# A change to a kernel

A Trainium2 kernel in raw Bass. Each change is traced through the code before it is run; then its result is given, and at the end why.

## The inputs

From the reference program:

~~~python
D_MODEL = 1024
BATCH = 1
SEQ = 512
DEPTH = 1
PLE_DIM = 256
MLA_HEADS = 4
QK_NOPE_DIM = 128
QK_ROPE_DIM = 64
QK_HEAD_DIM = QK_NOPE_DIM + QK_ROPE_DIM
V_HEAD_DIM = 128
Q_LORA_RANK = 256
KV_LORA_RANK = 128
ROPE_THETA = 10000.0
MLA_WIDTH = MLA_HEADS * V_HEAD_DIM
Q_BLOCK = 128
MLSTM_HEADS = 4
MLSTM_HEAD_DIM = 128
MLSTM_WIDTH = MLSTM_HEADS * MLSTM_HEAD_DIM
CONV_WIDTH = 4
CHUNK = 64
D_MIX = MLA_WIDTH + MLSTM_WIDTH
IN_SIZES = (Q_LORA_RANK, KV_LORA_RANK, QK_ROPE_DIM, MLSTM_WIDTH, MLSTM_WIDTH, MLSTM_WIDTH, MLSTM_WIDTH, MLSTM_HEADS, MLSTM_HEADS)
D_IN = sum(IN_SIZES)
D_FF = ((8 * D_MODEL + 3 * 256 - 1) // (3 * 256)) * 256
EPS = 1e-6
DIFF_HEADS = 4
DIFF_HEAD_DIM = 64
DIFF_WIDTH = DIFF_HEADS * 2 * DIFF_HEAD_DIM
FOX_HEADS = 8
FOX_HEAD_DIM = 64
FOX_WIDTH = FOX_HEADS * FOX_HEAD_DIM
MIX_WIDTH = DIFF_WIDTH + FOX_WIDTH
IN_COLS = 3 * DIFF_WIDTH + 3 * FOX_WIDTH + FOX_HEADS
D_FF_2 = 4 * D_MODEL
N_BUCKETS = 32
MAX_DISTANCE = 128
NEG = -1e30
def setup_inputs(seed=0):
    out = dict(first_inputs(seed))
    for name, value in second_inputs(seed + 1).items():
        if name != "x":
            out[name + "_2"] = value
    return out
def setup_inputs(seed=0):
    import zlib
    import numpy as np
    out = dict(_drawn_inputs(seed))
    spreads = {}
    factors = {'q_norm': 4.841,
     'kv_norm': 2.756,
     'conv_b': 14.835,
     'gate_bias_i': 200.0,
     'b_f_2': 48.032,
     'lam_q1_2': 200.0,
     'lam_k1_2': 4.229,
     'lam_q2_2': 120.336,
     'lam_k2_2': 21.592,
     'subln_g_2': 2.743,
     'mlstm_norm': 5.226}
    for name, (base, spread) in spreads.items():
        noise = np.random.default_rng([zlib.crc32(name.encode()), seed]).standard_normal(out[name].shape)
        drawn = base * np.exp(spread * noise) if base else spread * noise
        out[name] = __import__('jax').numpy.asarray(drawn.astype(out[name].dtype))
    for name, factor in factors.items():
        out[name] = (out[name] * factor).astype(out[name].dtype)
    return out
~~~

## The kernel

This version passes the check below. Parts that the changes do not touch are left out, as marked.

~~~python
import math
from contextlib import ExitStack
import numpy as np
import concourse.bass as bass
from concourse import mybir
F32 = mybir.dt.float32
F32R = mybir.dt.float32r
I32 = mybir.dt.int32
ALU = mybir.AluOpType
ACT = mybir.ActivationFunctionType
AXIS_X = mybir.AxisListType.X
P = 128
# ... lines 13 to 15 left out
KD = D // P
EPS = 1e-6
NEG = -1e30
Q_RANK, KV_RANK, ROPE, NOPE, MLA_V, MLA_H = 256, 128, 64, 128, 128, 4
ML_H, ML_D, ML_W, TAPS = 4, 128, 512, 4
FF1 = 2816
KF1 = FF1 // P
PLE = 256
C_KV, C_ROPE = Q_RANK, Q_RANK + KV_RANK
C_MQ = C_ROPE + ROPE
C_MK, C_MV, C_MO, C_MI = (C_MQ + n * ML_W for n in (1, 2, 3, 4))
C_MF = C_MI + ML_H
MLA_SCALE = float(np.float32((NOPE + ROPE) ** -0.5))
ML_SCALE = float(np.float32(ML_D ** -0.5))
# ... lines 30 to 37 left out
BUCKETS, MAX_DISTANCE = 32, 128
BIAS_W = 2 * P
DOWN = 2.0 ** -32
CLAMP = 2.0 ** 58
OVERFLOWS = 2.0 ** 28.5
SMALLEST = 2.0 ** -50
# ... lines 44 to 52 stand in the diff
          ("up_0_rest", HALF2 - 4), ("down_0", 2 * KD), ("up_1", HALF2), ("down_1", 2 * KD)]
GROUP = 4
SLAB0, NSLABS = {}, 0
for _name, _n in PHASES:
    SLAB0[_name] = NSLABS
    NSLABS += _n
SLAB0["glu"], SLAB0["up_0"] = SLAB0["glu_rest"] - GROUP, SLAB0["up_0_rest"] - GROUP
OUT1 = [SLAB0["out1"] + n for n in range(KD)]
# ... lines 61 to 63 left out
def out_slot(slabs, m):
    return slabs[m] % 2
def used_by(slabs, m):
    return slabs[m] + 1
# ... lines 68 to 81 left out
for _n, (_name, _t, _a) in enumerate(NORMS):
# ... lines 83 to 99 left out
H0 = {"attn_post": 0, "attn_post_b": KD, "ffn_post": 2 * KD, "ple": 3 * KD, "post_2": 4 * KD, "post_2_b": 5 * KD, "mlp_post_2": 6 * KD}
U0 = [0, KD, 3 * KD, 4 * KD, 5 * KD]
SPLITS = ([f"mv{t}" for t in range(ST)] + ["kpe0", "kpe1"] + CONV[0:2] + ["cq0", "cq1", "ckv"] + CONV[2:]
          + ["qpe0"] + [f"v{t}" for t in range(ST)] + ["kn0", "qn0", "kn1", "qn1", "qpe1", "kn2", "kn3", "qn2", "qn3"] + ["p0", "p1"]
          + ["dq0", "dk0"] + [f"bias{h}" for h in range(4)] + [f"dv{t}" for t in range(ST)]
          + ["dq1", "dk1", "dq2", "dk2", "dq3", "dk3", "fq0", "fk0", "fq1", "fk1"]
          + ["ncum"] + [f"fv{t}" for t in range(ST)] + ["fq2", "fk2", "fq3", "fk3"])
SPLIT_NO = {name: n for n, name in enumerate(SPLITS)}
# ... lines 108 to 116 left out
            return a, v
        v -= HEADS[a] * ST
def halves(key, *steps):
    return {step: (key, n * KD // 2, (n + 1) * KD // 2) for n, step in enumerate(steps)}
def quarters(key, first):
# ... lines 122 to 128 stand in the diff
                  for key in EXPANDED}
EXPANSION_BLOCK = {"qpe0": 0, "qpe1": 2, "v0": 4, "v1": 4, "v2": 4, "v3": 4, "kn0": 0, "kn1": 1, "kn2": 2, "kn3": 3, "qn0": 4, "qn1": 6,
# ... lines 131 to 145 stand in the diff
def fill_begun(a, step):
    f = FILLS[a].get(step)
    return f[0] if f and f[1] == 0 else None
def fill_ended(a, step):
    f = FILLS[a].get(step)
    return f[0] if f and f[2] == (KD // 2 if f[0][:2] == "oa" else KD) else None
PROJECTED = ["dq0", "dk0", "dq1", "dk1", "dq2", "dk2", "dq3", "dk3", "fq0", "fk0", "fq1", "fk1", "fq2", "fk2", "fq3", "fk3"]
# ... lines 153 to 189 left out
    return slice(j * HALF, (j + 1) * HALF)
def operand_tiles(key):
    h = int(key[2])
    return (df_tiles(h) if key[0] == "d" else FX_TILES[h])[key[1]]
def low_tiles(key):
# ... lines 195 to 201 stand in the diff
def at(n, it, per):
    return it * per + n
def at_head(a, step, lag):
    first = 0
    for other in PASSES[a] if a in PASSES else PASSES["first"]:
# ... lines 207 to 213 left out
def plan_psum(sem):
    uses, freed = {}, {}
    def use(key, bank, full, free, turns=1, step=0):
        uses[key] = (bank, freed.get(bank), full)
        freed[bank] = (free[0], free[1] + (turns - 1) * step)
    def slab(name, n=0):
        return (sem.slab_used, SLAB0[name] + n + 1)
# ... lines 221 to 224 left out
        use(("stat", name), bank_of, (sem.stat_ready, n + 1), (sem.root_done, n + 1))
        use(("spread", name), bank_of, (sem.spread_ready, n + 1), (used, value))
    def fill(key):
        own = SECOND_FILL_BANK if key in SECOND_FILLS else STAT_BANK
        if key[:2] == "oa":
# ... lines 230 to 235 stand in the diff
            n = EXPANDED.index(key)
            filled = slab(EXPANSION_SLAB[key]) if key in LAST_EXPANSION else (sem.expanded, sum(k not in LAST_EXPANSION for k in EXPANDED[:n + 1]))
            use(key, own, filled, (sem.rope_read, 2 + int(key[3])) if key[:3] == "qpe" else split(key))
        elif key == "mlstat":
            use(("stat", "ml"), STAT_BANK, (sem.stat_ready, NORM_NO["ml"] + 1), (sem.ml_mean, 1))
        elif key[:6] == "mlnorm":
            h = int(key[6])
            filled = (sem.spread_ready, NORM_NO["ml"] + 1) if h == ML_H - 1 else (sem.ml_spread, h + 1)
            use(("spread", f"ml{h}"), own, filled, (sem.head_normed, h + 1))
        else:
            use(key, own, slab(key), (sem.projected, PROJECTED.index(key) + 1))
    def attention(g):
        for step in range(units_of(g) + LAG_TAIL[g]):
            if fill_begun(g, step) and fill_begun(g, step) not in SECOND_FILLS:
# ... lines 250 to 264 left out
    def second_fills(g):
        for step in range(units_of(g) + LAG_TAIL[g]):
            if fill_begun(g, step) in SECOND_FILLS:
                fill(fill_begun(g, step))
    for t in range(ST):
        use(f"mv{t}", t, slab("mv", 3), split(f"mv{t}"))
    stat("attn_pre", sem.rstd_copied, 1)
    use("rg", 4, slab("rg"), (sem.rope_read, 1))
    use("lambda", 6, (sem.lambda_ready, 1), (sem.lambda_exp, 1))
    for n, name in enumerate(("cq0", "cq1", "ckv")):
        use(name, (5, 6, 0)[n], slab(name), (sem.rank_copied, n + 1))
    for n, name in enumerate(DENSE):
# ... lines 277 to 279 left out
        taken = (sem.gate_in, int(name[2]) + 1) if name[1] == "o" else (sem.conv_in, CONV.index(name) + 1)
        use(name, (1, 2, 3, 5, 6, 0, 1, 2, 3, 0, 6, 5)[n], slab(name), taken)
# ... lines 282 to 285 left out
    for m in range(KD - 2):
        use(("out1", m, 0), 1 + m % 2, (sem.slab_used, used_by(OUT1, m)), (sem.out_copied, m + 1))
    for m in (KD - 2, KD - 1):
        use(("out1", m, 0), 1 + m % 2, (sem.part_done, m - KD + 3), (sem.out_copied, m + 1))
    for m in (KD - 2, KD - 1):
        use(("out1", m, 1), 4 + m % 2, (sem.slab_used, used_by(OUT1, m)), (sem.out_copied, m + 3))
# ... lines 292 to 300 left out
    for i in range(4):
        use(("glu", i), (5, 6, 2, 3)[i], (sem.slab_used, SLAB0["glu"] + i + 1), glu_free(i), KF1 // 2, 2)
    for i in range(2):
        use(("down1", i), i, (sem.slab_used, SLAB0["down1"] + 3 * i + 3), (sem.out_copied, KD + 2 + i + 1), 4, 2)
    stat("ffn_post", sem.y_scaled, Y0["ffn_post"] + KD)
    for n in range(KD):
        use(f"proj{n}", (2, 3, 4, 5, 6, 0, 1, 2)[n], (sem.slab_used, SLAB0["proj"] + n // 4 + 1), (sem.proj_done, n + 1))
    for m in range(KD):
        use(("ple", m), (3, 4, 5, 6, 0, 1, 3, 4)[m], (sem.slab_used, SLAB0["ple"] + max(GROUP, m + 1)), (sem.ple_sigmoid, m + 1))
    stat("pre_2", sem.rstd_copied, 3)
    for n, name in enumerate(("dq0", "dk0", "dq1")):
        use(name, (5, 6, 4)[n], slab(name), (sem.projected, n + 1))
    for t in range(ST):
        use(f"dv{t}", t, slab("dv", 3), split(f"dv{t}"))
# ... lines 315 to 317 left out
    for t in range(ST):
        use(f"fv{t}", (2, 6, 3, 4)[t], slab("fv", 3), split(f"fv{t}"))
# ... lines 320 to 352 left out
class Semaphores:
    def __init__(self, new):
        self.slab_hi = new("slab_hi")
        self.slab_lo = new("slab_lo")
# ... lines 357 to 394 left out
        self.out_gate = new("out_gate")
        self.gate_in = new("gate_in")
# ... lines 397 to 468 left out
def build(nc, xT, pT_in, pos_in, cols_in, square_in, onehot_in, relb_in, stream, out):
    scratch = nc.dram_tensor("bias_rows", [DF_H, S], F32, kind="Internal").ap()
    decay_rows = nc.dram_tensor("decay_rows", [ML_H, S], F32, kind="Internal").ap()
    with ExitStack() as ctx:
        def sb(name, shape, dt):
            return ctx.enter_context(nc.sbuf_tensor(name, shape, dt))
# ... lines 475 to 511 left out
        sem = Semaphores(lambda name: ctx.enter_context(nc.semaphore(name)))
# ... lines 513 to 521 left out
        def full(eng, key, it=0, step=0):
# ... lines 523 to 579 left out
        def _(sp):
# ... lines 581 to 596 left out
            def twice(h):
                sp.wait_ge(sem.operand_lo, SPLIT_NO[f"dk{h}"] + 1)
                for j in range(2):
                    own, other = head_rows(j), head_rows(1 - j)
                    for tile in (df_tiles(h)["k"][j], df_tiles(h)["low"][j]):
                        sp.dma_start(arena[other, tile].bitcast(F32), arena[own, tile].bitcast(F32)).then_inc(key_twice[h], 16)
            def fox_query(p):
                sp.wait_ge(sem.operand_hi, SPLIT_NO[f"fq{p}"] + 1)
                for j in range(2):
                    own = head_rows(j)
                    sp.dma_start(arena[own, FX_TILES[p]["one"][j]].bitcast(F32), arena[own, FX_TILES[p]["q"][j]].bitcast(F32)).then_inc(fox_query_set[p], 16)
            def fox_key(p):
                sp.wait_ge(sem.operand_hi, SPLIT_NO[f"fk{p}"] + 1)
                for j in range(2):
                    own, other = head_rows(j), head_rows(1 - j)
                    sp.dma_start(arena[other, FX_TILES[p]["k"][j]].bitcast(F32), arena[own, FX_TILES[p]["k"][j]].bitcast(F32)).then_inc(fox_key_set[p], 16)
# ... lines 613 to 659 left out
        def _(pool):
# ... lines 661 to 688 left out
            for h in GATE_TANH.values():
                pool.wait_ge(sem.out_tanh, h - 1)
                nc.gpsimd.tensor_scalar(t(MO + h), t(MO + h), 1.0, 0.5, ALU.add, ALU.mult).then_inc(sem.out_gate, 1)
            pool.wait_ge(sem.hidden_scaled, KF1)
# ... lines 693 to 713 left out
        def _(pe):
# ... lines 715 to 723 left out
            def slab(n, slot, blk, width=P):
                return [w[:, slot, blk * P:blk * P + width] for w in (w_hi, w_lo)]
# ... lines 726 to 1022 left out
            def out1(m, c, part_, between=None):
# ... lines 1024 to 1026 left out
                for k in range(KD // 2 if begun else KD):
# ... lines 1028 to 1030 left out
                    last = three(o[:, part_], slab(0, out_slot(OUT1, m), k), pair(MIX_HI + k, MIX_LO + k, cols_=part_), k == 0 and not begun, k == last_k)
# ... lines 1032 to 1039 left out
            for m in range(KD - 2):
                out1(m, 0, slice(0, S)).then_inc(sem.slab_used, 1)
            for m in (KD - 2, KD - 1):
                out1(m, 0, EARLY).then_inc(sem.part_done, 1)
            out1(KD - 2, 1, LATE, at_place(3, stat, "attn_post")).then_inc(sem.slab_used, 1)
            out1(KD - 1, 1, LATE, at_place(0, spread, "attn_post")).then_inc(sem.slab_used, 1)
# ... lines 1046 to 1053 left out
            def glu(it):
                for i in range(4):
# ... lines 1056 to 1059 left out
                    for k in range(KD):
                        last = three(o[:, :], slab(0, slot, k), u(k), k == 0, k == KD - 1)
# ... lines 1062 to 1068 left out
            with pe.Fori(3, KF1 // 2) as it:
                glu(it)
            def down1(it):
                for i in range(2):
                    o = None
                    for n in range(3):
                        slot = arrived("down1", 3 * i + n, it, 6)
                        if n == 0:
                            key = ("down1", i)
# ... lines 1078 to 1080 left out
                        for k in range(SLAB * n, min(SLAB * n + SLAB, KF1)):
                            if first_turn(it) and i == 0:
                                pe.wait_ge(sem.hidden_lo, k + 1)
                            last = three(o[:, :], slab(0, slot, k % SLAB), pair(k, KF1 + k), k == 0, k == KF1 - 1)
                        last.then_inc(sem.slab_used, 1)
            down1(0)
            with pe.Fori(1, KD // 2) as it:
                down1(it)
            pe.wait_ge(sem.operand_lo, SPLIT_NO["p1"] + 1)
            for n in range(2):
                slot = arrived("proj", n)
                for m in range(4):
                    last = features(f"proj{4 * n + m}", slot, 2 * m, [u(6), u(7)])
# ... lines 1094 to 1098 left out
            group([("ple", m) for m in range(GROUP)], "ple", 2)
            for m in range(GROUP, KD):
                features(("ple", m), arrived("ple", m), 0, [gate_u(k) for k in range(KD)]).then_inc(sem.slab_used, 1)
            def first_projection(key, fresh, places):
                slot, o = arrived(key), claim(key)
                for k in range(KD):
                    if fresh:
                        u_ready(3, k)
                    last = three(o[:, :], slab(0, slot, k), u(k), k == 0, k == KD - 1)
# ... lines 1108 to 1115 left out
            def df_score(n, h, i):
# ... lines 1117 to 1123 left out
                for j in range(2):
                    o = claim(("score", "df", n, j))
                    queries = arena[:, df_tiles(h)["q"][j], i * P:w]
                    pe.matmul(o[:, 0:w], queries, arena[:, df_tiles(h)["k"][j], 0:w], start=True, stop=False)
                    pe.matmul(o[:, 0:w], queries, arena[:, df_tiles(h)["low"][j], 0:w], start=False, stop=False)
# ... lines 1129 to 1138 left out
            for n in range(KD // 2):
                slot = arrived("fv", n)
                for k in (2 * n, 2 * n + 1):
                    for i in range(ST):
                        o = claim(f"fv{i}") if k == 0 else bank[uses[f"fv{i}"][0]]
                        x = [part_[:, k, i * P:(i + 1) * P] for part_ in (u_hi, u_lo)]
                        last = three(o[:, :], x, slab(0, slot, (k % 2) * ST, S), k == 0, k == KD - 1)
# ... lines 1146 to 1150 left out
            def fx_score(n, h, i):
# ... lines 1152 to 1160 left out
                for queries, keys in (("q", "k"), ("one", "low")):
                    pe.matmul(o[:, 0:w], arena[:, FX_TILES[p][queries][j], i * P:w], arena[:, FX_TILES[p][keys][j], 0:w],
                              start=queries == "q", stop=False)
                pe.matmul(o[:, i * P:w], ident_r, mask_r, start=False, stop=True).then_inc(sem.score_ready, 1)
            attention("fx", {"fx": fx_score}, {"fx": lambda h, j: [fx_values(j)[:, h * P + n * FX_D:h * P + (n + 1) * FX_D] for n in range(2)]}, fx_fill)
            def ob(m, c, part_, between=None):
# ... lines 1167 to 1169 left out
                for k in range(KD // 2):
                    if (m, c) == (0, 0):
                        pe.wait_ge(sem.mix_lo, FX_SPLIT[2 * k + 1] + 1)
                    last = three(o[:, part_], slab(0, out_slot(OUT2B, m // 2), m % 2 * (KD // 2) + k), pair(MIX_HI + 4 + k, MIX_LO + 4 + k, cols_=part_), k == 0, k == KD // 2 - 1)
# ... lines 1174 to 1192 left out
            for half in range(2):
                first_loop = 0 if half else GROUP // 2
                peeled = 1 if half else 3 * GROUP // 2
                def up(it, half=half, first_loop=first_loop):
                    for i in range(2):
# ... lines 1198 to 1203 left out
                        for k in range(KD):
                            last = three(o[:, :], slab(0, slot, k), u(k), k == 0, k == KD - 1)
# ... lines 1206 to 1214 left out
                def down(it, tiles_=range(2), half=half):
                    for i in tiles_:
                        o = None
                        for n in range(2):
# ... lines 1219 to 1225 left out
                            for k in range(SLAB * n, SLAB * n + SLAB):
                                if first_turn(it) and i == 0:
                                    pe.wait_ge(sem.hidden_lo, KF1 + half * HALF2 + k + 1)
                                last = three(o[:, :], slab(0, slot, k % SLAB), pair(k, HALF2 + k), k == 0, k == HALF2 - 1)
# ... lines 1230 to 1235 left out
            for c, part_ in enumerate(PARTS):
                o = claim(("last", c))
                for k in range(HALF2):
# ... lines 1239 to 1241 left out
                    last = three(o[:, part_], slab(0, slot, k % SLAB), pair(k, HALF2 + k, cols_=part_), k == 0, k == HALF2 - 1)
# ... lines 1243 to 1257 left out
        def _(act):
            def slab_hi(s, it=0, step=0):
                s += 1
                if isinstance(it, int) and at(s, it, step) >= NSLABS:
                    return
                act.wait_ge(slab_loaded[s % 2], at((s // 2 + 1) * 16, it, step // 2 * 16))
                if s >= 2:
                    act.wait_ge(sem.slab_used, at(s - 1, it, step))
                nc.scalar.activation(w_hi[:, s % 2], raw[:, s % 2], ACT.Copy).then_inc(sem.slab_hi, 1)
            def out_hi(slabs, m):
                slab_hi(slabs[m] - 1)
# ... lines 1269 to 1273 left out
            def stacked_hi(name, pair_, src, scale=1.0):
                for j in range(2):
                    own = head_rows(j)
                    ins = nc.scalar.activation(arena[own, pair_[j]], src[own, :], ACT.Copy, scale=scale)
                ins.then_inc(sem.operand_hi, 1)
            def root(name, width, eps="eps"):
                i = token_tiles(name)
                own = slice(i[0], i[-1] + 1)
                o = full(act, ("stat", name))
                sums = o[:, i[0] * P::P] if name == "mlp_post_2_b" else o[:, own]
                nc.scalar.activation(roots[:, RSTD0[name], own], sums, ACT.Sqrt, scale=1.0 / width, bias=col(eps)).then_inc(sem.root_done, 1)
# ... lines 1285 to 1309 left out
            def pre_hi_by_parts(r, name, norm, gain, between, begun=0):
                for c, part_ in enumerate(PARTS):
# ... lines 1312 to 1401 left out
            slab_hi(SLAB0[DENSE[0]])
            rank_square(2)
            def convolved(n):
                h, keys = n // 2, n % 2
                acc = conv_tile(n)
                act.wait_ge(sem.conv_done, n + 1)
                nc.scalar.activation(acc, acc, ACT.Silu).then_inc(sem.conv_silu, 1)
                act.wait_ge(sem.conv_silu, n + 1)
                operand_hi(CONV[n], ar((KH if keys else QH) + h), acc, ML_SCALE if keys else 1.0)
            def out_gates(*heads):
                for h in heads:
# ... lines 1413 to 1420 stand in the diff
                if name[1] == "o":
                    continue
                if name == "mq2":
                    out_gates(0, 1)
                n = CONV.index(name)
# ... lines 1426 to 1439 left out
                if n == 2:
                    for k, name in enumerate(("cq0", "cq1", "ckv")):
# ... lines 1442 to 1476 left out
            def first_head(step):
                if step in ROTARY_SPLIT:
                    n = ROTARY_SPLIT[step]
                    act.wait_ge(sem.rope_added, 2 + n)
                    stacked_hi(f"qpe{n}", A_QPE[2 * n:2 * n + 2], t(TMP), MLA_SCALE)
                if step in GATE_TANH:
                    h = GATE_TANH[step]
                    act.wait_ge(sem.gate_in, h + 1)
# ... lines 1485 to 1491 left out
            def first_convert(step):
                if step in FIRST_CONVERT:
                    slab_hi(SLAB0[FIRST_CONVERT[step]])
# ... lines 1495 to 1497 left out
            def copy_and_square(name, norm, slabs, it):
                for i in range(2):
                    for n in range(slabs):
                        slab_hi(SLAB0[name] + slabs * i + n, it, 2 * slabs)
                    o = full(act, (name, i), it, 2 * slabs)
# ... lines 1503 to 1508 left out
            def out1(m, c, part_):
                o = full(act, ("out1", m, c))
# ... lines 1511 to 1514 left out
            for m in range(KD - 2):
                out_hi(OUT1, m + 2)
                out1(m, 0, slice(0, S))
                if m + 1 < GROUP:
                    aside_hi(FIRST["glu"][m + 1])
            for m in (KD - 2, KD - 1):
                out1(m, 0, EARLY)
            root("attn_post", D)
            out1(KD - 2, 1, LATE)
            part_hi("attn_post", "ffn_pre_norm", 0, 0)
            out1(KD - 1, 1, LATE)
# ... lines 1526 to 1551 left out
            with act.Fori(3, KF1 // 2) as it:
                glu(it)
            nc.scalar.activation(root_table[:, :], col("one"), ACT.Sqrt)
            copy_and_square("down1", "ffn_post", 3, 0)
# ... lines 1556 to 1558 left out
            with act.Fori(1, KD // 2) as it:
                copy_and_square("down1", "ffn_post", 3, it)
            slab_hi(SLAB0["proj"])
# ... lines 1562 to 1565 left out
            def keep_projection(*tiles_):
                for n in tiles_:
                    act.wait_ge(sem.y_scaled, Y0["ffn_post"] + n + 1)
                    nc.scalar.activation(t(n), full(act, f"proj{n}")[:, :], ACT.Copy).then_inc(sem.proj_done, 1)
            gate_hi(0)
            slab_hi(SLAB0["proj"] + 1)
# ... lines 1572 to 1575 left out
            slab_hi(SLAB0["ple"])
# ... lines 1577 to 1579 left out
            slab_hi(SLAB0["ple"] + 1)
# ... lines 1581 to 1584 left out
            slab_hi(SLAB0["ple"] + 2)
            gate_hi(7)
            slab_hi(SLAB0["ple"] + 3)
            def next_hi(k):
                act.wait_ge(sem.h_done, H0["ple"] + k + 1)
                nc.scalar.activation(u_hi[:, k], h_sb[:, k], ACT.Copy, scale=col("ln_attn_pre_2", k)).then_inc(sem.u_hi, 1)
                nc.scalar.activation(t(k), h_sb[:, k], ACT.Square).then_inc(sem.sq_done, 1)
            def gate(m):
                o = full(act, ("ple", m))
                if m >= 2:
                    act.wait_ge(sem.h_done, H0["ple"] + m - 1)
# ... lines 1596 to 1598 left out
            slab_hi(SLAB0["ple"] + 4)
# ... lines 1600 to 1603 left out
            slab_hi(SLAB0["ple"] + 5)
# ... lines 1605 to 1607 left out
            slab_hi(SLAB0["ple"] + 6)
# ... lines 1609 to 1611 left out
            slab_hi(SLAB0["ple"] + 7)
# ... lines 1613 to 1674 left out
            def fx_head(step):
                h = at_head("fx", step, LAG_HEAD["fx"])
                if h == FX_H - 1:
                    own = fx_split_rows(h)
                    nc.scalar.activation(arena[own, MIX_HI + 4 + h // 2], full(act, ("ctx", "fx", h))[head_rows(0), :], ACT.Copy).then_inc(sem.mix_hi, 1)
# ... lines 1680 to 1683 left out
                if h in FX_SPLIT:
                    own = fx_split_rows(h)
                    act.wait_ge(sem.ctx_summed, h + 1)
                    nc.scalar.activation(arena[own, MIX_HI + 4 + h // 2], tiles[own, MO + h // 2], ACT.Copy).then_inc(sem.mix_hi, 1)
# ... lines 1688 to 1727 left out
            for half in range(2):
                first = KF1 + half * HALF2
# ... lines 1730 to 1762 left out
            for c, (name, part_) in enumerate((("mlp_post_2", EARLY), ("mlp_post_2_b", LATE))):
# ... lines 1764 to 1771 left out
        def _(dve):
# ... lines 1773 to 1785 left out
            def slab_lo(s, it=0, step=0):
                s += 1
                if isinstance(it, int) and at(s, it, step) >= NSLABS:
                    return
                dve.wait_ge(sem.slab_hi, at(s + 1, it, step))
                low(w_lo[:, s % 2], raw[:, s % 2], w_hi[:, s % 2]).then_inc(sem.slab_lo, 1)
            def out_lo(slabs, m):
                slab_lo(slabs[m] - 1)
# ... lines 1794 to 1799 left out
            def stacked_lo(name, hi, lo, src, scale, swap):
                dve.wait_ge(sem.operand_hi, SPLIT_NO[name] + 1)
                for j in range(2):
                    own = head_rows(j)
                    ins = low(arena[head_rows(1 - j) if swap else own, lo[j]], src[own, :], arena[own, hi[j]], scale)
# ... lines 1805 to 1828 left out
            def inverse_root(name):
                n = RSTD0[name]
                dve.wait_ge(sem.root_done, NORM_NO[name] + 1)
                if name not in ("ml", "df"):
                    i = token_tiles(name)
                    own = slice(i[0], i[-1] + 1)
                    nc.vector.reciprocal(rstds[:, n, own], roots[:, n, own]).then_inc(sem.rstd_done, 1)
# ... lines 1836 to 1879 left out
            def post_norm_by_parts(name, gain, r, pre_gain, between):
                for c, part_ in enumerate(PARTS):
                    own = name + "_b" * c
                    factor = rstd(own)
# ... lines 1884 to 1887 left out
                    def scaled(k):
                        if k >= 2:
                            dve.wait_ge(sem.h_done, H0[own] + k - 1)
                        stt(tiles[:, TMP + k % 2, part_], tiles[:, k, part_], col(gain, k), factor[:, part_], ALU.mult, ALU.mult).then_inc(sem.y_scaled, 1)
                    def added(k):
                        dve.wait_ge(sem.y_scaled, Y0[own] + k + 1)
# ... lines 1894 to 1981 left out
            def rotary_angles():
# ... lines 1983 to 1994 left out
                bound = float(np.float32(3.1415925))
# ... lines 1996 to 2049 left out
            slab_lo(SLAB0[DENSE[0]])
# ... lines 2051 to 2053 left out
            def convolved(n):
                h, keys = n // 2, n % 2
                dve.wait_ge(sem.conv_silu, n + 1)
                operand_lo(CONV[n], ar((KL if keys else QL) + h), conv_tile(n), ar((KH if keys else QH) + h), ML_SCALE if keys else 1.0)
# ... lines 2058 to 2062 left out
                stt(early[:, RANK_RAW[2]], early[:, RANK_RAW[2]], col("kv_norm"), factor[:, :], ALU.mult, ALU.mult).then_inc(sem.rank_scaled, 1)
            def out_gate(h):
                tt(t(MO + h), full(dve, f"mo{h}")[:, :], t(RSTD), ALU.mult).then_inc(sem.gate_in, 1)
            def near_bias():
                dve.wait_ge(sem.bias_row, 1)
                nc.vector.tensor_scalar(bias_rows[:, 0:BIAS_W], bias_rows[:, 0:BIAS_W], bias_rows[:, S - 1:S], None, ALU.subtract)
                nc.vector.memset(bias_rows[:, BIAS_W:S - 1], NEG).then_inc(sem.bias_near, 1)
            for i, name in enumerate(DENSE):
                if name[1] == "o":
# ... lines 2072 to 2079 stand in the diff
                acc, o = conv_tile(n), conv_input(n)
                z = full(dve, CONV[n])
                if n >= 2:
                    dve.wait_ge(sem.conv_done, n - 1)
                tt(o, z[:, :], t(RSTD), ALU.mult).then_inc(sem.conv_in, 1)
                slab_lo(SLAB0[name] + 1)
# ... lines 2086 to 2094 left out
                if n:
                    convolved(n - 1)
                if n == 7:
                    convolved(7)
                if n == 1:
                    ranks_scaled()
                elif n == 2:
                    for k, name in enumerate(("cq0", "cq1", "ckv")):
                        operand_lo(name, ar(RANK_LOW[k]), early[:, RANK_RAW[k]], ar(RANK[k]))
            dve.wait_ge(sem.gate_cols_done, 1)
            def qpe_taken(key):
                n, swapped = divmod(int(key[3]), 2)
                if not swapped:
                    dve.wait_ge(sem.operand_lo, SPLIT_NO["qpe0" if n else "kpe1"] + 1)
                tt(t(TMP + swapped), full(dve, key)[:, :], early[:, SIN if swapped else COS], ALU.mult).then_inc(sem.rope_read, 1)
                if swapped:
# ... lines 2111 to 2117 stand in the diff
                    stt(every, full(dve, ("stat", "ml"))[:, 0:ML_H * ST], 1.0 / ML_D, guard, ALU.mult, ALU.add).then_inc(sem.ml_mean, 1)
                    inverse_root("ml")
                elif key[:6] == "mlnorm":
                    ml_normed(int(key[6]))
            def first_split(key):
# ... lines 2123 to 2161 left out
            def first_contexts(step):
                h = at_head("ml", step, LAG_HEAD["ml"])
                if h is not None:
                    dve.wait_ge(sem.sq_done, SQ0["ml"] + h + 1)
                    dve.wait_ge(sem.out_gate, h + 1)
# ... lines 2167 to 2169 left out
            def first_head(step):
                if step == ML_STAT - 3:
                    ml_guard()
                if step - 1 in ROTARY_SPLIT:
                    n = ROTARY_SPLIT[step - 1]
                    both = A_QPE[2 * n:2 * n + 2]
                    stacked_lo(f"qpe{n}", both, both, t(TMP), MLA_SCALE, swap=True)
# ... lines 2177 to 2182 left out
            def first_convert(step):
                if step - 1 in FIRST_CONVERT:
                    slab_lo(SLAB0[FIRST_CONVERT[step - 1]])
# ... lines 2186 to 2189 left out
            def sum_squares(name, norm, slabs, it):
                for i in range(2):
                    for n in range(slabs):
                        slab_lo(SLAB0[name] + slabs * i + n, it, 2 * slabs)
# ... lines 2194 to 2218 left out
            def glu(it):
                for i in range(4):
# ... lines 2221 to 2233 left out
                    else:
# ... lines 2235 to 2238 left out
                        hidden(m, m, KF1, 0, it)
# ... lines 2240 to 2243 left out
            with dve.Fori(3, KF1 // 2) as it:
                glu(it)
            clear_sum("ffn_post")
            sum_squares("down1", "ffn_post", 3, 0)
            for k in range(2):
                operand_lo(f"p{k}", u_lo[:, 6 + k], t(TMP + k), u_hi[:, 6 + k])
            with dve.Fori(1, KD // 2 - 1) as it:
                sum_squares("down1", "ffn_post", 3, it)
            sum_squares("down1", "ffn_post", 3, KD // 2 - 1)
            slab_lo(SLAB0["proj"])
            inverse_root("ffn_post")
            def then_ple(k):
                if k == 1:
                    slab_lo(SLAB0["proj"] + 1)
                dve.wait_ge(sem.u_hi, U0[2] + k + 1)
                low(arena[:, KD + k], h_sb[:, k], arena[:, k]).then_inc(sem.u_lo, 1)
                if k in (2, 4, 6, 7):
                    slab_lo(SLAB0["ple"] + k // 2 - (k < KD - 1))
# ... lines 2262 to 2265 left out
            def ple(m):
# ... lines 2267 to 2271 left out
            ple(0)
            slab_lo(SLAB0["ple"] + 4)
            ple(1)
            next_lo(0)
            ple(2)
            next_lo(1)
            slab_lo(SLAB0["ple"] + 5)
            ple(3)
            next_lo(2)
            ple(4)
            next_lo(3)
            slab_lo(SLAB0["ple"] + 6)
            ple(5)
# ... lines 2285 to 2287 left out
            slab_lo(SLAB0["ple"] + 7)
            ple(6)
            add_all("pre_2", 2, 3)
            next_lo(6)
            ple(7)
# ... lines 2293 to 2305 left out
            def projected_lo(key):
                scale = {"dq": DF_SCALE, "fq": FX_SCALE}.get(key[:2], 1.0)
                queries = key[1] == "q"
                stacked_lo(key, operand_tiles(key), operand_tiles(key) if queries else low_tiles(key), t(TMP), scale, swap=queries)
# ... lines 2310 to 2384 left out
            def fx_head(step):
                h = at_head("fx", step, LAG_HEAD["fx"])
                if h is not None:
                    o, own, p = full(dve, ("ctx", "fx", h)), head_rows(h % 2), h // 2
                    if h == FX_H - 1:
                        mix_low(FX_SPLIT[h], own, 4 + p, o[head_rows(0), :])
                    else:
                        dve.wait_ge(sem.ctx_taken, h + 1)
                        tt(tiles[own, MO + p], tiles[own, MO + p], o[own, :], ALU.add).then_inc(sem.ctx_summed, 1)
                h = at_head("fx", step - 2, LAG_HEAD["fx"])
                if h in FX_SPLIT:
                    own, p = fx_split_rows(h), h // 2
                    mix_low(FX_SPLIT[h], own, 4 + p, tiles[own, MO + p])
# ... lines 2398 to 2445 left out
            for half in range(2):
                first = KF1 + half * HALF2
# ... lines 2448 to 2494 left out
            for c, (name, part_) in enumerate((("mlp_post_2", EARLY), ("mlp_post_2_b", LATE))):
# ... lines 2496 to 2505 left out
def blocks(w, rows, columns):
    return np.concatenate([w[r * P:(r + 1) * P, c] for r in rows for c in columns], axis=1)
# ... lines 2508 to 2513 left out
def each_tile(w, c, width):
    return [slab for n in range(c, c + width, P) for slab in by_feature(w, slice(n, n + P))]
def pack(i):
    w = i["w_in"]
    zeros = np.zeros((D, P), np.float32)
# ... lines 2519 to 2522 left out
    swap = np.r_[ROPE // 2:ROPE, 0:ROPE // 2]
    slabs = by_token(w, C_MV) + by_feature(gates1, slice(0, P)) + each_tile(w, 0, Q_RANK + KV_RANK)
    for name in DENSE:
        slabs += each_tile(w, {"q": C_MQ, "k": C_MK, "o": C_MO}[name[1]] + int(name[2]) * P, P)
    uq, ukv, head, head_kv = i["w_uq"], i["w_ukv"], NOPE + ROPE, NOPE + MLA_V
    def rotary(n):
        return [blocks(uq, range(2), [np.concatenate([h * head + NOPE + order for h in (2 * n, 2 * n + 1)])]) for order in (np.arange(ROPE), swap)]
    def queries(h):
# ... lines 2531 to 2537 stand in the diff
    set_aside = list(first)
    for w in gate_up[GROUP:]:
        slabs += by_feature(w, slice(0, P))
    slabs += each_tile(i["w_down"], 0, D)
    for c in (0, D // 2):
        slabs.append(np.concatenate([blocks(i["w_ple_proj"], range(2), [slice(n, n + P)]) for n in range(c, c + D // 2, P)], axis=1))
    slabs += by_group(i["w_ple_gate"]) + each_tile(i["w_ple_gate"], GROUP * P, D - GROUP * P)
    w = i["w_in_2"]
    for h in range(4):
        slabs += each_tile(w, h * P, P) + each_tile(w, W2 + h * P, P)
        if h == 0:
            slabs += by_token(w, 2 * W2)
    gates2[:, 0:FX_H] = w[:, 6 * W2:6 * W2 + FX_H]
    fox = [each_tile(w, 3 * W2 + h * P, P) + each_tile(w, 4 * W2 + h * P, P) for h in range(4)]
    slabs += fox[0] + by_feature(gates2, slice(0, P)) + fox[1] + by_token(w, 5 * W2) + fox[2] + fox[3]
    o = [np.concatenate([blocks(i["w_out_2"], range(4 * half, 4 * half + 4), [slice(n * P, (n + 1) * P)]) for n in (m, m + 1)], axis=1)
         for half in range(2) for m in range(0, KD, 2)]
    first = by_group(i["w_up_2"])
    slabs += o
    set_aside += first
    for half in range(2):
        first = GROUP * P if half == 0 else FF2 // 2
        slabs += each_tile(i["w_up_2"], first, (half + 1) * FF2 // 2 - first)
        slabs += each_tile(i["w_down_2"][half * FF2 // 2:(half + 1) * FF2 // 2], 0, D)
    stream = np.zeros((NSLABS + NASIDE, P, SLAB * P), np.float32)
    assert len(slabs) == NSLABS and len(set_aside) == NASIDE
    for n, s in enumerate(slabs + set_aside):
        stream[n, :, :s.shape[1]] = s
    return stream
def columns(i):
    c = np.zeros((P, NCOLS), np.float32)
    def put(name, v):
        v = np.ascontiguousarray(v).reshape(-1, P).T
# ... lines 2571 to 2578 left out
    for n, name in enumerate(("lam_q1_2", "lam_q2_2", "lam_k1_2", "lam_k2_2")):
# ... lines 2580 to 2583 left out
    n = np.arange(P) % (ROPE // 2)
    c[:, COLS["inv_freq"]] = np.float32(10000.0) ** (-(2 * n).astype(np.float32) / np.float32(ROPE))
    c[:, COLS["sign"]] = np.where(np.arange(P) % ROPE < ROPE // 2, -1.0, 1.0)
# ... lines 2587 to 2590 left out
def bucket_of(dist):
    exact = BUCKETS // 2
    d = np.maximum(dist, 1).astype(np.float32)
    large = exact + (np.log(d / np.float32(exact)) / np.float32(math.log(MAX_DISTANCE / exact)) * np.float32(BUCKETS - exact))
    return np.where(dist < exact, dist, np.minimum(large.astype(np.int32), BUCKETS - 1))
def kernel(**inputs):
# ... lines 2597 to 2599 left out
    for name, a in inputs.items():
        a = np.asarray(a)
        i[name.removesuffix("_2") + "_2" if name.endswith("_2") else name] = a[0] if name not in ("rel_bias_2",) else a
    far = np.arange(S)[None, :]
    dist = BIAS_W - 1 - far
    onehot = ((bucket_of(np.maximum(dist, 0)) == np.arange(BUCKETS)[:, None]) & (dist >= 0)).astype(np.float32)
    onehot[BUCKETS - 1, S - 1] = 1.0
    square = np.zeros((P, 3, P), np.float32)
    square[:, 0] = np.eye(P, dtype=np.float32)
    square[:, 1] = np.triu(np.full((P, P), NEG, np.float32), 1)
    square[:, 2] = square[::-1, 0]
    arrays = {
        "xT": np.ascontiguousarray(i["x"].T), "pT": np.ascontiguousarray(i["p"][0].T), "positions": i["positions"],
        "columns": columns(i), "square": square, "onehot": onehot, "rel_bias": np.ascontiguousarray(i["rel_bias_2"]), "stream": pack(i),
# ... lines 2614 to 2619 left out
    return np.ascontiguousarray(r.results[0]["out_hT"].T)[None]
~~~

## The check

Each version is built for the chip and then run in the instruction-level simulator with its race detector on. The run must end, and the outputs must be finite and agree with the reference within bounds. A version can fail by a data race, a semaphore race, a deadlock, NaN or inf, wrong values, a read of memory that it has not written, or a refusal by the build. The simulator fills memory that was never written with NaN and refuses most reads of bytes that still belong to an earlier tile.

## Change 1, to the kernel above

~~~diff
--- before.py
+++ after.py
@@ -44,9 +44,9 @@
 WARM = 4
 SLAB = 8
 CONV = [f"m{c}{h}" for h in range(ML_H) for c in "qk"]
-DENSE = [f"m{c}{h}" for h in range(ML_H) for c in "qko"[:2 + (h < 2)]] + ["mo2", "mo3"]
+DENSE = [f"m{c}{h}" for h in range(ML_H) for c in "qko"[:2 + (h < 2)]] + ["mo2"]
 PHASES = [("mv", 4), ("rg", 1), ("cq0", 1), ("cq1", 1), ("ckv", 1)] + [(key, 1) for key in DENSE] + [
-          ("exp0", 1), ("exp1", 1), ("exp2", 1), ("out1", KD), ("glu_rest", 2 * KF1 - 4), ("down1", 3 * KD), ("proj", 2), ("ple", KD),
+          ("exp0", 1), ("mo3", 1), ("exp1", 1), ("exp2", 1), ("out1", KD), ("glu_rest", 2 * KF1 - 4), ("down1", 3 * KD), ("proj", 2), ("ple", KD),
           ("dq0", 1), ("dk0", 1), ("dv", 4), ("dq1", 1), ("dk1", 1), ("dq2", 1), ("dk2", 1), ("dq3", 1), ("dk3", 1),
           ("fq0", 1), ("fk0", 1), ("gates2", 1), ("fq1", 1), ("fk1", 1), ("fv", 4),
           ("fq2", 1), ("fk2", 1), ("fq3", 1), ("fk3", 1), ("out2a", KD // 2), ("out2b", KD // 2),
@@ -122,7 +122,7 @@
     return {first + n: (key, 2 * n, 2 * n + 2) for n in range(4)}
 def eighth(m, step):
     return {step + n: (f"oa{m}", 2 * n, 2 * n + 2) for n in range(2)}
-EXPANSIONS = {0: "qpe0", 1: "qpe1", 3: "v0", 5: "v1", 7: "v2", 8: "v3", 10: "kn0", 11: "qn0", 13: "kn1", 14: "qn1",
+EXPANSIONS = {0: "qpe0", 1: "qpe1", 6: "v0", 7: "v1", 8: "v2", 9: "v3", 12: "kn0", 13: "qn0", 14: "kn1", 15: "qn1",
               16: "qpe2", 17: "qpe3", 19: "kn2", 20: "kn3", 21: "qn2", 23: "qn3"}
 EXPANDED = list(EXPANSIONS.values())
 EXPANSION_SLAB = {key: ("exp0", "exp1", "exp2")[(key in ("kn0", "kn1", "kn2", "kn3", "qn0", "qn1")) + 2 * (key in ("qpe2", "qpe3", "qn2", "qn3"))]
@@ -131,15 +131,17 @@
                    "qpe2": 0, "qpe3": 2, "qn2": 4, "qn3": 6}
 LAST_EXPANSION = ("v3", "kn3", "qn3")
 ML_STAT, ML_SPREAD = 24, 26
-GATE_TANH = {4: 2, 10: 3}
+LAST_GATE_AT = (2, 3, 4, 5)
+GATE_TANH = {4: 2, 9: 3}
 FILLS = {"first": ({step: (key, 0, KD) for step, key in EXPANSIONS.items()}
+                   | {step: ("mo3", 2 * n, 2 * n + 2) for n, step in enumerate(LAST_GATE_AT)}
                    | {ML_STAT: ("mlstat", 0, KD)} | {ML_SPREAD + h: (f"mlnorm{h}", 0, KD) for h in range(ML_H)}
                    | {32: ("out1_0", 4, 6), 33: ("out1_0", 6, 8), 34: ("out1_1", 4, 6), 35: ("out1_1", 6, 8)}),
          "df": (halves("dk1", 0, 1) | halves("dq2", 2, 3) | halves("dk2", 4, 5) | halves("dq3", 6, 7) | halves("dk3", 8, 9)
                 | halves("fq0", 10, 11) | halves("fk0", 12, 13) | halves("gates2", 14, 15) | halves("fq1", 16, 17) | halves("fk1", 18, 19)),
          "fx": (quarters("fq2", 0) | quarters("fk2", 4) | quarters("fq3", 8) | quarters("fk3", 12)
                 | eighth(0, 16) | eighth(1, 18) | eighth(2, 20) | eighth(3, 23) | eighth(4, 25) | eighth(5, 28) | eighth(6, 31) | eighth(7, 34))}
-FIRST_CONVERT = {5: "exp0", 10: "exp1", 22: "exp2"}
+FIRST_CONVERT = {10: "mo3", 12: "exp1", 22: "exp2"}
 ROTARY_SPLIT = {3: 0, 19: 1}
 SECOND_OUT = 24
 ASIDE_HI, ASIDE_LO = 34, 35
@@ -195,7 +197,7 @@
     h = int(key[2])
     return (df_tiles(h) if key[0] == "d" else FX_TILES[h])["low"]
 PROB, MO, TMP, SSUM, SQ, RSTD, NTILES = 0, 4, 8, 10, 11, 13, 14
-SECOND_FILL_BANK, SECOND_FILLS = 6, ("qpe1", "v1", "v3", "qn0", "qn1", "qpe3", "kn3", "qn3", "mlnorm0", "mlnorm2", "fk2", "fk3", "oa1", "oa3", "oa5", "oa7")
+SECOND_FILL_BANK, SECOND_FILLS = 6, ("qpe1", "v0", "v2", "qn0", "qn1", "qpe3", "kn3", "qn3", "mlnorm0", "mlnorm2", "fk2", "fk3", "oa1", "oa3", "oa5", "oa7")
 PT_BANKS, STAT_BANK = {"ml": (3, 4), "mla": (3, 4), "df": (3, 4), "fx": (2, 3, 4)}, 7
 SCORE_BANKS = {"ml": (2, 0, 1), "mla": (0, 1, 2), "df": (0, 1, 2, 6), "fx": (0, 1)}
 CTX_BANKS = {"ml": (5,), "mla": (5,), "df": (5,), "fx": (5,)}
@@ -230,6 +232,8 @@
             m = int(key[2])
             filled = (sem.slab_used, SLAB0["out2a"] + m // 2 + 1) if m % 2 else (sem.part_ready, m // 2 + 1)
             use(key, own, filled, (sem.part_kept, m + 1))
+        elif key == "mo3":
+            use(key, own, slab(key), (sem.gate_in, ML_H))
         elif key == "gates2":
             use(key, STAT_BANK, slab(key), (sem.forget_in, 1))
         elif key in EXPANDED:
@@ -1413,8 +1417,7 @@
                     act.wait_ge(sem.gate_in, h + 1)
                     nc.scalar.activation(t(MO + h), t(MO + h), ACT.Sigmoid).then_inc(sem.out_gate, 1)
             for i, name in enumerate(DENSE):
-                if i < len(DENSE) - 1:
-                    slab_hi(SLAB0[name] + 1)
+                slab_hi(SLAB0[name] + 1)
                 if i == 0:
                     root("cq", Q_RANK)
                     root("ckv", KV_RANK)
@@ -2072,8 +2075,7 @@
                     if name == "mo3":
                         near_bias()
                     out_gate(int(name[2]))
-                    if i < len(DENSE) - 1:
-                        slab_lo(SLAB0[name] + 1)
+                    slab_lo(SLAB0[name] + 1)
                     continue
                 n = CONV.index(name)
                 h = n % 2 * ML_H + n // 2
@@ -2111,7 +2113,9 @@
                     dve.wait_ge(sem.rope_read, 3 + 2 * n)
                     tt(t(TMP), t(TMP), t(TMP + 1), ALU.add).then_inc(sem.rope_added, 1)
             def first_taken(key):
-                if key[:3] == "qpe":
+                if key == "mo3":
+                    out_gate(ML_H - 1)
+                elif key[:3] == "qpe":
                     qpe_taken(key)
                 elif key == "mlstat":
                     every = rstds[:, RSTD0["ml"]:RSTD0["ml"] + ML_H].rearrange("p h n -> p (h n)")
@@ -2531,7 +2535,8 @@
         return blocks(uq, range(2), [slice(h * head, h * head + NOPE)])
     values = [ukv[:, h * head_kv + NOPE:(h + 1) * head_kv] for h in range(MLA_H)]
     keys = [ukv[:, h * head_kv:h * head_kv + NOPE] for h in range(MLA_H)]
-    slabs += [np.concatenate(x, axis=1) for x in (rotary(0) + values, keys + [queries(0), queries(1)], rotary(1) + [queries(2), queries(3)])]
+    expansions = [np.concatenate(x, axis=1) for x in (rotary(0) + values, keys + [queries(0), queries(1)], rotary(1) + [queries(2), queries(3)])]
+    slabs += expansions[:1] + each_tile(w, C_MO + 3 * P, P) + expansions[1:]
     gate_up = [w[:, n:n + P] for n in range(0, FF1, P) for w in (i["w_gate"], i["w_up"])]
     o, first = each_tile(i["w_out"], 0, D), by_group(np.concatenate(gate_up[:GROUP], axis=1))
     slabs += o
~~~

### Trace

1. The hunks in order.
   - `DENSE` loses "mo3", leaving 11 names. `PHASES` puts an "mo3" slab after "exp0", so the stream runs mo2, exp0, mo3, exp1, exp2.
   - `EXPANSIONS` moves v0..v3 to steps 6, 7, 8, 9 and kn0/qn0/kn1/qn1 to 12..15.
   - `LAST_GATE_AT = (2, 3, 4, 5)` is new. `GATE_TANH` becomes {4: 2, 9: 3}, mo3 joins `FILLS["first"]`, and `FIRST_CONVERT` becomes {10: "mo3", 12: "exp1", 22: "exp2"}.
   - `SECOND_FILLS` (bank 6) now holds v0 and v2 in place of v1 and v3.
   - `plan_psum.fill` gets an "mo3" case: full on `slab(key)`, free on `(sem.gate_in, ML_H)`.
   - ScalarE and VectorE drop the `i < len(DENSE) - 1` guard around `slab_hi` and `slab_lo`.
   - `first_taken` calls `out_gate(ML_H - 1)` for mo3.
   - `pack` places the mo3 tile after the first expansion.

2. Slab count and order. `DENSE` loses one slab and `PHASES` gains one, so `NSLABS` is unchanged. `pack` emits `expansions[:1]`, then `each_tile(w, C_MO + 3 * P, P)` (one tile), then `expansions[1:]`. The tile is D x 128 taken from `w_in`, the same columns as before. Contents match `PHASES`, and the `len(slabs) == NSLABS` assertion is met.

3. Conversion cadence. Let E = SLAB0["exp0"], so mo2 is slab E-1, mo3 is E+1 and exp1 is E+2. Since `slab_hi` begins with `s += 1`, the last `DENSE` trip, `slab_hi(SLAB0["mo2"] + 1)`, converts E+1 = mo3 into the other slot from exp0. It waits `slab_used >= E`, which means mo2 is consumed. `FIRST_CONVERT` at step 10, "mo3", converts E+2 = exp1 into exp0's slot after `slab_used >= E+1`. Step 12 converts E+3 and step 22 converts E+4. No slab is skipped or converted twice. Dropping the guards is therefore consistent with this order.

   One question remains about that E+1 wait: it only counts one more slab and does not name exp0. mo3 and exp0 finish in a different order from their numbers, so the counts have to be run by hand.

4. PSUM banks over the steps. Bank 7 (`STAT_BANK`) takes qpe0 at step 0, mo3 from step 2, v1 at step 7 and v3 at step 9. Bank 6 takes qpe1 at step 1, v0 at step 6 and v2 at step 8. qpe0 frees on `rope_read` 2. mo3 begins at step 2, where `fill_begun` returns it because its range starts at 0; steps 3, 4 and 5 continue it, and step 5 ends it because its end is 8 = KD. The pairs (0,2), (2,4), (4,6), (6,8) cover all eight blocks. The next claimant of bank 7 is v1, whose recorded release from mo3 is `gate_in >= 4`.

5. Run the counter `slab_used`. `slab("mo3")` is `(sem.slab_used, SLAB0["mo3"] + 1)` = E+2. After mo2 the counter is E.
   - exp0's slab is released by its last user: `filled = slab(EXPANSION_SLAB[key]) if key in LAST_EXPANSION` names v3, at step 9. The other exp0 users (qpe0, qpe1, v0, v1, v2) signal `sem.expanded`.
   - mo3 ends at step 5, so its own increment takes the counter to E+1.
   - Only v3's increment at step 9 can bring E+2.

   A count equal to "mo3 done" therefore does not exist before step 9.

6. Who waits for E+2? `first_taken("mo3")` calls `out_gate(3)`, which is `tt(t(MO + h), full(dve, f"mo{h}")[:, :], t(RSTD), ALU.mult).then_inc(sem.gate_in, 1)`. `full` takes the wait from `uses`, so VectorE stands on `slab_used >= E+2`. `gate_in` is 3 (mo0, mo1, mo2) and becomes 4 only after that wait.

7. Can TensorE reach v3 without `gate_in` 4? At step 7 it claims bank 7 for v1, and the plan gives that claim `gate_in >= 4`. The chain is: v1's claim needs `gate_in` 4; that needs `slab_used` E+2; that needs v3's matmuls at step 9; those follow v1 on TensorE, whose matmuls start and complete in program order by the Trainium skill's TensorE page, and v3 also claims bank 7 after v1. This is a closed cycle.

   Is there another source of the missing increment? exp1 cannot be consumed early: its conversion at step 10 is behind. Earlier slabs are already counted. TensorE's fill body is left out, so how it dispatches the key "mo3" is not visible; an extra increment there would displace every later count of `slab_used`. The printed waits leave the cycle standing. ScalarE also stalls: `GATE_TANH` at step 9 waits `gate_in >= 4`.

8. The other moved reader in the `DENSE` loop. The context retains `if name == "mo3": near_bias()` inside `for i, name in enumerate(DENSE)`. "mo3" is no longer in `DENSE`, so this call is dead, and the new `first_taken` branch only calls `out_gate(ML_H - 1)`. `near_bias` performs the subtraction on `bias_rows[:, 0:BIAS_W]`, the memset of `bias_rows[:, BIAS_W:S - 1]` to NEG and `then_inc(sem.bias_near, 1)`. No printed call replaces it, so `bias_near` stays 0. The consumer is left out; one waiting on it would wait for ever. This fault arrives later than step 7's, since the bias rows serve the second block's attention.

9. Remaining places. `GATE_TANH.values()` still yields 2, 3, so GpSimd's `pool.wait_ge(sem.out_tanh, h - 1)` for 1 and 2 is unchanged. The bank tuple for `DENSE` has 12 entries for 11 names, so no index runs out. `(sem.gate_in, int(name[2]) + 1)` still matches mo0..mo2, with mo3 the fourth. kn0 onward reads exp1 at step 12, after its conversion is requested at step 10. These close.

10. Weighing. The cycle of steps 5 to 7 (v1's claim, `gate_in` 4, `slab_used` E+2, v3) is met in the first attention pass and depends on no schedule. The lost `near_bias` call would most likely starve a later wait as well. The unseen TensorE fill body could instead reject the new key at build. The forecast is that the version deadlocks, with TensorE at v1 and VectorE at mo3's wait.

Verdict before the run: it deadlocks (chance of passing: 4 in 100).

### Result

The version deadlocked.

~~~text
DeadlockException: Deadlock detected!
simulate(): machine quiescent with 13 timeline(s) still parked — deadlock:
  Core 0: PE waits for DVE, DVE waits for PE.
  The program has branches, so an instruction said to be still to come may never run.
  Core 0: PE is stuck at I-1063 (Matmult, kernel.py:725): gate_in (Sem141) is 3 and must be >= 4. DVE I-8366 (TensorTensor, kernel.py:1782) would add 1, but DVE is stuck at it.
  Core 0: DVE is stuck at I-8366 (TensorTensor, kernel.py:1782): slab_used (Sem102) is 20 and must be >= 21. PE I-1106 (Matmult, kernel.py:727) would add 1, but comes 34 instructions after I-1063, where PE is stuck; 110 more instructions would add to it.
  Core 0: PL is stuck at I-340 (DMACopy, kernel.py:691): bias_near (Sem212) is 0 and must be >= 1. Nothing found on this core adds to it.
  Core 0: ACT is stuck at I-6430 (Activation, kernel.py:1277): expanded (Sem179) is 3 and must be >= 4. PE I-1065 (Matmult, kernel.py:727) would add 1, but comes 2 instructions after I-1063, where PE is stuck; 9 more instruction
~~~

## Trying a fix

Steps 5 to 7 found this: PE at gate_in 3 of 4 is v1's claim, DVE at slab_used 20 of 21 is mo3's wait, and E is 19. Step 8 explains PL's bias_near 0. The message is cut in ACT's line. Stream order and call need mending.

~~~diff
--- before.py
+++ after.py
@@ -47,5 +47,5 @@
 DENSE = [f"m{c}{h}" for h in range(ML_H) for c in "qko"[:2 + (h < 2)]] + ["mo2"]
 PHASES = [("mv", 4), ("rg", 1), ("cq0", 1), ("cq1", 1), ("ckv", 1)] + [(key, 1) for key in DENSE] + [
-          ("exp0", 1), ("mo3", 1), ("exp1", 1), ("exp2", 1), ("out1", KD), ("glu_rest", 2 * KF1 - 4), ("down1", 3 * KD), ("proj", 2), ("ple", KD),
+          ("mo3", 1), ("exp0", 1), ("exp1", 1), ("exp2", 1), ("out1", KD), ("glu_rest", 2 * KF1 - 4), ("down1", 3 * KD), ("proj", 2), ("ple", KD),
           ("dq0", 1), ("dk0", 1), ("dv", 4), ("dq1", 1), ("dk1", 1), ("dq2", 1), ("dk2", 1), ("dq3", 1), ("dk3", 1),
           ("fq0", 1), ("fk0", 1), ("gates2", 1), ("fq1", 1), ("fk1", 1), ("fv", 4),
@@ -142,5 +142,5 @@
          "fx": (quarters("fq2", 0) | quarters("fk2", 4) | quarters("fq3", 8) | quarters("fk3", 12)
                 | eighth(0, 16) | eighth(1, 18) | eighth(2, 20) | eighth(3, 23) | eighth(4, 25) | eighth(5, 28) | eighth(6, 31) | eighth(7, 34))}
-FIRST_CONVERT = {10: "mo3", 12: "exp1", 22: "exp2"}
+FIRST_CONVERT = {7: "exp0", 12: "exp1", 22: "exp2"}
 ROTARY_SPLIT = {3: 0, 19: 1}
 SECOND_OUT = 24
@@ -2073,6 +2073,4 @@
             for i, name in enumerate(DENSE):
                 if name[1] == "o":
-                    if name == "mo3":
-                        near_bias()
                     out_gate(int(name[2]))
                     slab_lo(SLAB0[name] + 1)
@@ -2104,4 +2102,5 @@
                     for k, name in enumerate(("cq0", "cq1", "ckv")):
                         operand_lo(name, ar(RANK_LOW[k]), early[:, RANK_RAW[k]], ar(RANK[k]))
+            near_bias()
             dve.wait_ge(sem.gate_cols_done, 1)
             def qpe_taken(key):
@@ -2537,5 +2536,5 @@
     keys = [ukv[:, h * head_kv:h * head_kv + NOPE] for h in range(MLA_H)]
     expansions = [np.concatenate(x, axis=1) for x in (rotary(0) + values, keys + [queries(0), queries(1)], rotary(1) + [queries(2), queries(3)])]
-    slabs += expansions[:1] + each_tile(w, C_MO + 3 * P, P) + expansions[1:]
+    slabs += each_tile(w, C_MO + 3 * P, P) + expansions
     gate_up = [w[:, n:n + P] for n in range(0, FF1, P) for w in (i["w_gate"], i["w_up"])]
     o, first = each_tile(i["w_out"], 0, D), by_group(np.concatenate(gate_up[:GROUP], axis=1))
~~~

With mo3 as slab 19 and exp0 as 20, slabs finish in numeric order: mo3 brings slab_used 20, v3 brings 21. Conversion of exp1 then takes mo3's slot and exp2 takes exp0's, each behind the right count. near_bias runs once before the attention. The risk is unseen code: whether u and t(RSTD) survive until step 5, and whether left-out lines assume the old slab order. A hidden race there would outweigh the counts, which close. Chance of passing: 77 in 100.

The patched version passed the check.

The run confirms the whole patch in the simulator; the patched version was not run on a chip. It cures both faults: the counts now rise in the order of use, and `near_bias()` is called again. It gives up the place of mo3 behind exp0 in the stream, not the fills at steps 2 to 5. Moving the conversion of exp1 from step 10 to 7 was not tested alone, so its need is unproven.

## Why change 1 failed

The deciding rule is in the code: `slab_used` counts releases and does not name slabs, so a slab's count is its own only when releases follow the stream order. Before the change, mo3 was a `DENSE` slab, released in order, and its trip called `near_bias()`. A chip would hang too: the Trainium skill's page on debugging hangs lists unsatisfiable semaphore waits as a cause.

The trace in hindsight. The forecast was right, and steps 5 to 7 decided it.

Step 7 is false in "ScalarE also stalls: `GATE_TANH` at step 9 waits `gate_in >= 4`": ScalarE is stuck earlier, at I-6430, with `expanded` 3 of 4.

Step 8's "This fault arrives later than step 7's" is not borne out: Pool is already parked at I-340 in the same stop. The lost call itself is real, and the patched version makes it again.

Step 8 rested on a left-out consumer, which the message now shows. Step 7 left the fill body open; the message settles that no build refusal came and the new key is dispatched.

Step 3's question was answered on one side only, and step 9's "These close" is too broad. mo3 brings `slab_used` to E+1 at step 5, before v3 has been filled at step 9. Yet E+1 is v3's `filled` count and the count behind which exp1 is converted into exp0's slot, so neither wait shows that exp0 has been used. The run stopped before this could show, and whether another wait covers it is not printed. The patch removes it, since there v3 brings its own count, 21.

To carry over. When a slab is moved in a stream whose readiness is one cumulative count, check that releases still follow the stream order. Where a later slab is released before an earlier one, the later slab's count comes late and the earlier slab's count comes too soon. Check also that no release a wait needs stands behind a claim that depends on that wait. When a name leaves a list, check each branch in loops over that list that tests for it.
